# A change to a kernel

A Trainium2 kernel in Tile. Each change is traced through the code before it is run; then its result is given, and at the end why.

## The inputs

From the reference program:

~~~python
D_MODEL = 1024
BATCH = 1
SEQ = 1024
DEPTH = 2
N_A_LAYERS = DEPTH // 2
N_B_LAYERS = DEPTH - N_A_LAYERS
CONV_WIDTH = 31
FOX_HEADS = 16
FOX_HEAD_DIM = D_MODEL // FOX_HEADS
MEM_LEN = 256
MEM_HEADS = 4
MEM_HEAD_DIM = D_MODEL // MEM_HEADS
D_FF = 4 * D_MODEL
Q_BLOCK = 128
RMS_EPS = 1e-6
LN_EPS = 1e-5
kernel_name = "yoco_conformer_fox_hybrid"
_drawn_inputs = setup_inputs
def setup_inputs(seed: int = 0) -> dict:
    key = jax.random.key(seed)
    ks = iter(jax.random.split(key, 40))
    def nrm(shape, scale):
        return jax.random.normal(next(ks), shape, jnp.float32) * scale
    def gain(shape):
        return 1.0 + nrm(shape, 0.05)
    D = D_MODEL
    return {
        "x": nrm((BATCH, SEQ, D), 1.0),
        "mem": nrm((BATCH, MEM_LEN, D), 1.0),
        "norm_mix_g": gain((DEPTH, D)),
        "norm_mem_g": gain((DEPTH, D)),
        "norm_memsrc_g": gain((DEPTH, D)),
        "norm_ff_g": gain((DEPTH, D)),
        "mem_wq": nrm((DEPTH, D, D), D ** -0.5),
        "mem_wk": nrm((DEPTH, D, D), D ** -0.5),
        "mem_wv": nrm((DEPTH, D, D), D ** -0.5),
        "mem_wo": nrm((DEPTH, D, D), 0.5 * D ** -0.5),
        "ff_w1": nrm((DEPTH, D, D_FF), D ** -0.5),
        "ff_w2": nrm((DEPTH, D_FF, D), 0.5 * D_FF ** -0.5),
        "conv_pw1_w": nrm((N_A_LAYERS, D, 2 * D), D ** -0.5),
        "conv_pw1_b": nrm((N_A_LAYERS, 2 * D), 0.02),
        "conv_dw_w": nrm((N_A_LAYERS, CONV_WIDTH, D), CONV_WIDTH ** -0.5),
        "conv_dw_b": nrm((N_A_LAYERS, D), 0.02),
        "conv_ln_g": gain((N_A_LAYERS, D)),
        "conv_ln_b": nrm((N_A_LAYERS, D), 0.02),
        "conv_pw2_w": nrm((N_A_LAYERS, D, D), 0.5 * D ** -0.5),
        "conv_pw2_b": nrm((N_A_LAYERS, D), 0.02),
        "kv_norm_g": gain((D,)),
        "kvf_w": nrm((D, 2 * D + FOX_HEADS), D ** -0.5),
        "fgate_b": 3.0 + nrm((FOX_HEADS,), 0.5),
        "fox_wq": nrm((N_B_LAYERS, D, D), D ** -0.5),
        "fox_wo": nrm((N_B_LAYERS, D, D), 0.5 * D ** -0.5),
        "final_norm_g": gain((D,)),
    }
def setup_inputs(seed=0):
    import zlib
    import numpy as np
    out = dict(_drawn_inputs(seed))
    spreads = {}
    factors = {'norm_mix_g': 3.057,
     'norm_mem_g': 8.0,
     'norm_memsrc_g': 8.0,
     'conv_pw1_b': 7.631,
     'conv_dw_b': 4.435,
     'conv_ln_g': 3.036,
     'conv_ln_b': 8.0,
     'kv_norm_g': 6.351}
    for name, (base, spread) in spreads.items():
        noise = np.random.default_rng([zlib.crc32(name.encode()), seed]).standard_normal(out[name].shape)
        drawn = base * np.exp(spread * noise) if base else spread * noise
        out[name] = __import__('jax').numpy.asarray(drawn.astype(out[name].dtype))
    for name, factor in factors.items():
        out[name] = (out[name] * factor).astype(out[name].dtype)
    return out
~~~

## The kernel

This version passes the check below. Parts that the changes do not touch are left out, as marked.

~~~python
import math
from contextlib import ExitStack, contextmanager
from functools import partial
from collections import defaultdict, deque
from itertools import chain
import concourse.bass as bass
import concourse.tile as tile
from concourse import mybir
from concourse._compat import with_exitstack
from concourse.masks import make_causal_mask, make_identity
F32 = mybir.dt.float32
F32R = mybir.dt.float32r
AF = mybir.ActivationFunctionType
ALU = mybir.AluOpType
AX = mybir.AxisListType
PSUM = bass.MemoryType.PSUM
P = 128
D = 1024
S = 1024
NCH = D // P
HALF = 512
MEM = 256
MEM_HEADS = 4
FF = 4096
FFC = 1024
HEADS = 16
HD = 64
TAPS = 31
PAD = TAPS - 1
SMALL_FIRST = 4000
PROJECT_STEPS = 3
DELAYS = (3, 1)
HALVES = (slice(0, HALF), slice(HALF, S))
SEVEN = ("a11", "a12", "s2", "s1", "s3", "s4", "a22")
SEVEN_TURN = ("a11", "a12", "s2", "s3", "s1", "a22", "s4")
SEVEN_LAST = ("a11", "a12", "s2", "s1", "s4", "s3", "a22")
ENDING_FIRST = ("a11", "a12", "s2", "s1")
WEIGHT = {"a11": "b11", "a12": "b21", "s2": "t2", "s3": "t3", "s1": "t1", "a22": "t4", "s4": "b22"}
SUM = {"a11": 0, "a12": 0, "s2": 1, "s3": 1, "a22": 1, "s1": 2, "s4": 2}
SPLIT_FIRST = ("a11", "a12")
AHEAD = 4
ROWS = ((slice(0, HD), slice(HD, P)), (slice(HD, P), slice(0, HD)))
RMS_EPS = 1e-6
LN_EPS = 1e-5
COLS = {}
# ... lines 46 to 53 left out
NCOLS = _n
class Halves:
    def __init__(self, pool):
        self.tiles = [
            [pool.tile([P, HALF], F32, name=f"x{c}{t}") for t in range(2)] for c in range(NCH)
        ]
    def __getitem__(self, index):
        _, c, sl = index
        t = sl.start // HALF
        return self.tiles[c][t][:, sl.start - t * HALF : sl.stop - t * HALF]
@with_exitstack
def trunk(ctx, tc, a, out):
    nc = tc.nc
    act, dve, pool, pe = nc.scalar, nc.vector, nc.gpsimd, nc.tensor
    const = ctx.enter_context(tc.tile_pool(name="const", bufs=1))
    wp = ctx.enter_context(tc.tile_pool(name="w", bufs=2))
    dram = ctx.enter_context(tc.tile_pool(name="dram", bufs=1, space=bass.MemoryType.DRAM))
    par = const.tile([P, NCOLS], F32, name="par")
    nc.sync.dma_start(par, a["par"])
    ident = const.tile([P, P], F32, name="ident")
    make_identity(nc, ident)
    mean_col = const.tile([P, 1], F32, name="mean_col")
    dve.memset(mean_col, 1.0 / D)
    mhalf = const.tile([P, 8], F32, name="mhalf")
    dve.memset(mhalf, -0.5)
    def col(name, i):
        return par[:, COLS[name] + i : COLS[name] + i + 1]
    @contextmanager
    def in_order(engines=None):
        traced = nc.cur_bb.bb.instructions
        last = traced[-1]
        yield
        start = next(k for k in reversed(range(len(traced))) if traced[k] is last) + 1
        before = {}
        for i in traced[start:]:
            if engines and i.engine not in engines:
                continue
            if i.engine in before:
                tc.add_manual_dep(
# ... lines 93 to 98 left out
    def open_x():
        xp = xpool.enter_context(tc.tile_pool(name="x", bufs=1, side="right", reuse_waits="tile"))
        return Halves(xp)
    def load_x(x, src, sl):
        for c in range(NCH):
            nc.sync.dma_start(x[:, c, sl], src[:, c, sl])
    X = open_x()
    nrm = ctx.enter_context(tc.tile_pool(name="nrm", bufs=2))
    opool = ctx.enter_context(tc.tile_pool(name="ops", bufs=8))
    ps = ctx.enter_context(tc.tile_pool(name="ps", bufs=2, space=PSUM))
    def bank(p):
        return p.tile([P, HALF], F32, name="mm", tag="mm")
    def banks(n):
        return tc.tile_pool(name="pm", bufs=n, space=PSUM, reuse_waits="tile")
    def low(lo, src, hi):
        dve.tensor_tensor(lo, src, hi.bitcast(F32), op=ALU.subtract)
    def split(hi, lo, src):
        act.copy(hi, src)
        low(lo, src, hi)
    def token_mean(*accs):
        nb = accs[0].shape[-1] // P
        t = bank(ps)
        means = [t[:, i * nb : (i + 1) * nb] for i in range(len(accs))]
        for m, acc in zip(means, accs):
            for b in range(nb):
                pe.matmul(m[:, b : b + 1], acc[:, b * P : (b + 1) * P], mean_col, start=True, stop=True)
        return means
    def spread(v):
        nb = v.shape[-1]
        r = bank(ps)
        with tc.high_priority(offset=SMALL_FIRST):
            for b in range(nb):
                pe.matmul(
                    r[:, b * P : (b + 1) * P], v[:, b : b + 1].to_broadcast([P, P]), ident,
                    start=True, stop=True,
                )
        return r[:, : nb * P]
    def sum_of_squares(chunks):
        n = chunks[0].shape[-1]
        acc = nrm.tile([P, HALF], F32, name="acc", tag="t", bufs=4)[:, :n]
        for c, ch in enumerate(chunks):
            if c == 0:
                act.activation(acc, ch, AF.Square)
            else:
                sq = nrm.tile([P, HALF], F32, name="t", tag="t", bufs=4)[:, :n]
                act.activation(sq, ch, AF.Square)
                dve.tensor_tensor(acc, acc, sq, op=ALU.add)
        return acc
    def add_squares(acc, ch):
        sq = nrm.tile([P, HALF], F32, name="sq", tag="t", bufs=4)
        act.activation(sq, ch, AF.Square)
        if acc is None:
            return sq
        dve.tensor_tensor(acc, acc, sq, op=ALU.add)
        return acc
    def inverse_rms(chunks, eps):
        acc = sum_of_squares(chunks)
        with tc.high_priority(offset=SMALL_FIRST):
            return rms_of_sums([acc], eps)
    def rms_of_sums(accs, eps, name="r"):
        m, *rest = token_mean(*accs)
        nb = m.shape[-1]
        v = nrm.tile([P, 4], F32, name="v")[:, :nb]
        dve.tensor_scalar(v, m, eps, None, op0=ALU.add)
        for x in rest:
            dve.tensor_tensor(v, x, v, op=ALU.add)
        r = nrm.tile([P, 4], F32, name=name)[:, :nb]
        pool.tensor_tensor(r, v, mhalf[:, :nb], op=ALU.pow)
        return r
    def rmsnorm_split(tiles, chunks, gain=None, rb=None):
# ... lines 169 to 172 left out
        for c, ch in enumerate(chunks):
            t = nrm.tile([P, HALF], F32, name="h", tag="t", bufs=4)[:, :n]
# ... lines 175 to 184 left out
    def operand_tile(p):
        return p.tile([P, 2, 2, HALF], F32R, name="op", tag="op")
    def operands():
        return [
            [t[:, i].rearrange("p h n -> p (h n)") for i in range(2)]
            for t in (operand_tile(opool) for _ in range(NCH))
        ]
    def normalize(hs, gain, sl, rb=None):
        rmsnorm_split(
            [[y[:, sl] for y in h] for h in hs], [X[:, c, sl] for c in range(NCH)], gain, rb
        )
    def weights(src, gain=None):
        return loaded(raw_weights(src), gain)
    def raw_weights(src):
        raw = wp.tile([P, NCH, P], F32, name="raw", tag="raw", bufs=2)[:, :, : src.shape[-1]]
        nc.sync.dma_start(raw, src)
        return raw
    def loaded(raw, gain=None):
        n = raw.shape[-1]
        if gain:
            g = par[:, COLS[gain] : COLS[gain] + NCH].unsqueeze(2).to_broadcast([P, NCH, n])
            dve.tensor_tensor(raw, raw, g, op=ALU.mult)
        wh = wp.tile([P, NCH, P], F32R, name="wh", tag="wh")[:, :, :n]
        wl = wp.tile([P, NCH, P], F32R, name="wl", tag="wl")[:, :, :n]
        split(wh, wl, raw)
        return wh, wl
    def passes(a, b):
        return ((a[0], b[0]),) if len(a) == 1 else ((a[1], b[0]), (a[0], b[1]), (a[0], b[0]))
    def product(out_ps, terms):
        terms = [p for t in terms for p in passes(*t)]
        for i, (x, y) in enumerate(terms):
            pe.matmul(out_ps, x, y, start=i == 0, stop=i == len(terms) - 1)
    def by_weights(w, hs, sl):
        return [
            ([x[:, k, :] for x in w], [x[:, sl] for x in hs[k]]) for k in range(len(hs))
        ]
    def linear(pm, get, n, hs, evac, sls=HALVES):
        for m in range(n):
            w = get(m)
            for sl in sls:
                t = bank(pm)
                product(t, by_weights(w, hs, sl))
                evac(m, sl, t)
    def linear_by_halves(pm, get, n, hs, evac):
        for sl in HALVES:
            linear(pm, get, n, hs, evac, (sl,))
    def add_to_x(m, sl, t):
        dve.tensor_tensor(X[:, m, sl], t, X[:, m, sl], op=ALU.add)
    def conv_layer(pm, prep):
        with tc.tile_pool(name="conv", bufs=2) as cp:
# ... lines 235 to 237 left out
            def padded():
                u = cp.tile([P, 2, (PAD + S) // 2], F32, name="u")
                pool.memset(u[:, :, : PAD // 2], 0.0)
                return u
            pairs = tap_sums(cp)
            def layer_norm(s, acc):
                nm = nrm.tile([P, 4], F32, name="nm")
# ... lines 245 to 247 left out
                C = [X[:, m, HALVES[s]] for m in range(NCH)]
# ... lines 249 to 255 left out
            def add_x(m, sl, t):
                x = nrm.tile([P, HALF], F32, name="x", tag="t", bufs=4)
                nc.sync.dma_start(x, a["xT"][:, m, sl])
                dve.scalar_tensor_tensor(
                    X[:, m, sl], t, col("pw2_b", m), x, op0=ALU.add, op1=ALU.add
                )
            def gate_weights(m):
                return [weights(a["pw1"][2 * m + j]) for j in (1, 0)]
# ... lines 264 to 270 left out
            acc = [cp.tile([P, HALF], F32, name=f"acc{s}", bufs=1) for s in range(2)]
# ... lines 272 to 291 left out
            def get(m):
                if m in (3, 5):
                    split_ahead(*(("wk", "kv"), ("fox_wq", "mix1"))[m // 4])
                return weights(a["pw2"][m])
            linear(pm, get, NCH, ss, add_x)
    fox_first = {}
    def split_ahead(name, gain):
        parts = fox_first[name] = [dram.tile([P, NCH, P], F32, name=f"{name}{x}") for x in "hl"]
        for d, w in zip(parts, weights(a[name][0], gain)):
            nc.sync.dma_start(d, w.bitcast(F32))
    def gated_unit(pm, cp, m, ws, hs, u, sl):
        sg = cp.tile([P, HALF], F32, name="sg")
# ... lines 304 to 314 left out
    def tap_sums(cp):
        n = TAPS // 2
        w = par[:, COLS["dw_w"] : COLS["dw_w"] + NCH * TAPS].rearrange("p (m t) -> p m t", m=NCH)
        sums = cp.tile([P, NCH, n + 1], F32, name="sums", bufs=1)
        dve.tensor_copy(sums[:, :, n : n + 1], w[:, :, 2 * n :])
        two = w[:, :, : 2 * n].rearrange("p m (t s) -> p m t s", s=2)
        dve.tensor_tensor(sums[:, :, :n], two[:, :, :, 0], two[:, :, :, 1], op=ALU.add)
        return sums
    def convolve(cp, m, u, sums):
        n, k = S // 2, TAPS // 2
        even, odd = u[:, 0, :], u[:, 1, :]
        d0 = cp.tile([P, n + k], F32, name="d0")
        d1 = cp.tile([P, n + k - 1], F32, name="d1")
        dve.tensor_tensor(d0, even[:, : n + k], odd[:, : n + k], op=ALU.subtract)
        dve.tensor_tensor(d1, even[:, 1 : n + k], odd[:, : n + k - 1], op=ALU.subtract)
        both = cp.tile([P, n], F32, name="both")
# ... lines 331 to 346 left out
    mats = [
        (
            dram.tile([P, NCH, D], F32, name=f"mqk{layer}"),
            dram.tile([NCH, P, NCH, P], F32, name=f"mvo{layer}"),
# ... lines 351 to 355 left out
    def prep_pools(n):
        with tc.tile_pool(name="prep", bufs=2) as pp, tc.tile_pool(name="pps", bufs=n, space=PSUM) as pq:
            yield pp, pq
    def memory_matrices(pp, pq, layer):
        wq, wk, wv, wo = (a[f"mem_{n}{layer}"] for n in ("wq", "wk", "wv", "wo"))
        ad, vd = mats[layer]
        def get(src):
            raw = pp.tile([P, NCH, P], F32, name="praw", bufs=3)
            nc.sync.dma_start(raw, src)
            return raw
        mem = pp.tile([P, NCH, MEM], F32, name="mem", bufs=1)
        nc.sync.dma_start(mem, a["memT"])
        if layer == 0:
            r = inverse_rms([mem[:, c, :] for c in range(NCH)], RMS_EPS)
            rt = const.tile([P, MEM // P], F32, name="mem_r")
            rs = const.tile([P, MEM], F32, name="mem_rs")
# ... lines 372 to 374 left out
        for h in range(MEM_HEADS):
            kv = []
            for w, n in ((wk, "kt"), (wv, "vt")):
# ... lines 378 to 381 left out
                o = pp.tile([P, 2, MEM], F32, name=n, bufs=1)
# ... lines 383 to 394 left out
            for j in range(2):
                x = get(wq[h, j])
                for g in range(2):
                    t = bank(pq).rearrange("p (f m) -> p f m", f=2)
                    o = pp.tile([P, 4, P], F32, name="o").rearrange("p (f b) n -> p f (b n)", f=2)
# ... lines 400 to 409 left out
            for j in range(2):
                x = get(wo[h, j])
                for mc in range(2):
# ... lines 413 to 420 left out
                    o = pp.tile([P, 4, P], F32, name="o")
# ... lines 422 to 429 left out
    def mem_attention(layer):
        ad, vd = mats[layer]
        with (
            banks(4) as pm,
            tc.tile_pool(name="mps", bufs=2, space=PSUM, reuse_waits="tile") as pq,
            tc.tile_pool(name="mp", bufs=1) as pp,
            tc.tile_pool(name="mt", bufs=2) as tp,
        ):
            A = operands()
            for c in range(NCH):
                raw = wp.tile([P, NCH, P], F32, name="raw", tag="raw", bufs=2)
                nc.sync.dma_start(raw.rearrange("p k n -> p (k n)"), ad[:, c, :])
                split(*A[c], raw.rearrange("p k n -> p (k n)"))
            def scores(xs, sc, blk):
                scale = sc[:, blk : blk + 1]
                for g in range(2):
# ... lines 446 to 453 left out
                    p = tp.tile([P, HALF], F32, name="p", bufs=3)
                    mx = tp.tile([P, 2], F32, name="mx")
                    dve.reduce_max(mx, s.rearrange("p (h m) -> p h m", h=2), axis=AX.X)
                    nb = tp.tile([P, 2], F32, name="nb")
                    dve.tensor_scalar(nb, mx, scale, -1.0, op0=ALU.mult, op1=ALU.mult)
                    rs = tp.tile([P, 2], F32, name="rs")
# ... lines 460 to 469 left out
            def transposed(pt, blk, g, p):
                t = bank(pq)
                for i in range(4):
                    pe.transpose(t[:, i * P : (i + 1) * P], p[:, i * P : (i + 1) * P], ident)
                split(
                    *(x[:, 4 * g : 4 * g + 4, blk * P : (blk + 1) * P] for x in pt),
                    t.rearrange("p (k q) -> p k q", k=4),
                )
# ... lines 478 to 480 left out
            for sl in HALVES:
                scs.append(tp.tile([P, 16], F32, name="sc")[:, :4])
                r = inverse_rms([X[:, c, sl] for c in range(NCH)], RMS_EPS)
                dve.tensor_scalar(scs[-1], r, 1.0 / math.sqrt(D // MEM_HEADS), None, op0=ALU.mult)
            for sl, sc in zip(HALVES, scs):
                sums = None
                pt = [pp.tile([P, NCH, HALF], F32R, name=f"pt{x}") for x in "hl"]
                probs = [[x[:, k, :] for x in pt] for k in range(NCH)]
                xs = [[pp.tile([P, HALF], F32R, name=f"xs{x}{c}") for x in "hl"] for c in range(NCH)]
# ... lines 490 to 502 left out
                for m in range(NCH):
                    w, t = early[m] if m < len(early) else (weights(vd[m]), bank(pq))
                    rest = slice(half if m < len(early) else 0, HALF)
                    product(t[:, rest], by_weights(w, probs, rest))
                    add_to_x(m, sl, t)
# ... lines 508 to 512 left out
    def mlp(layer, firsts_r, seconds, copy=None, ending=None):
        w1, w2 = a[f"ff_w1{layer}"], a[f"ff_w2{layer}"]
        xs = dram.tile([P, NCH, S], F32, name=f"xs{layer}")
        UP = FF // 256
        ud = {
            x: dram.tile([P, 2, UP, HALF] if x in SPLIT_FIRST else [P, UP, HALF], F32, name=f"u{x}{layer}")
# ... lines 519 to 522 left out
        urgent, before, after = defaultdict(list), defaultdict(list), defaultdict(list)
        tags = ("wh", "wl", "raw")
        with (
            tc.tile_pool(name="more", bufs=6, reuse_waits="tile") as more,
            tc.tile_pool(name="mw", bufs=2, reuse_waits="tile") as pw,
            banks(6) as pm,
        ):
            def operand(x):
                ts = [operand_tile(opool if x in ENDING_FIRST else more) for _ in range(2)]
                return [(t[:, 0, i, :], t[:, 1, i, :]) for t in ts for i in range(2)], ts
            raw_tiles = [
                [pw.tile([P, NCH, P], F32, name=f"r{i}{j}", bufs=1) for j in range(2)] for i in range(2)
            ]
            def load_raw(g, j):
                if g < UP:
                    src = w1[g // 4 * 8 + g % 4 + 4 * j]
                else:
                    src = w2[(g - UP) // 4, g % 4 + 4 * j]
                r = raw_tiles[g % 2][j]
                nc.sync.dma_start(r, src)
                for i in range(2):
                    raws[g, f"b{i + 1}{j + 1}"] = r[:, 4 * i : 4 * i + 4, :]
            def combine(g, name):
                x, y = {"t1": ("b12", "b11"), "t2": ("b22", "t1"), "t3": ("b22", "b12"), "t4": ("b21", "t2")}[name]
                t = raws[g, "b12"] if name == "t3" else pw.tile([P, 4, P], F32, name="t", bufs=5)
                (dve if g in (2, 3, UP, UP + 1) else pool).tensor_tensor(t, raws[g, x], raws[g, y], op=ALU.subtract)
                raws[g, name] = t
            def fetch_high(n):
                w = wp.tile([P, NCH, P], F32R, name="w", tag=tags[len(highs) % 3], bufs=2)
                highs[n] = w[:, :4, :], w[:, 4:, :]
                act.copy(highs[n][0], raws[steps[n][:2]])
            def fetch_low(n):
                hi, lo = fetched[n] = highs[n]
                low(lo, raws[steps[n][:2]], hi)
            steps, again = [], {}
            for g in (1, 0):
                steps += [
                    (g, b, x, (g, c), pm)
                    for b, x, c in (("b11", "a11", "c11"), ("b21", "a12", "c11"), ("b12", "a11", "c12"), ("b22", "a12", "c12"))
                ]
            seconds_of = (("b11", "a21", "c21"), ("b12", "a21", "c22"), ("b21", "a22", "c21"), ("b22", "a22", "c22"))
            for b, x, c in seconds_of:
                again[len(steps)] = {"b11": 4, "b21": 5, "b12": 6, "b22": 7}[b]
                steps.append((0, b, x, (0, c), pm))
            for b, x, c in (seconds_of[k] for k in (0, 2, 1, 3)):
                steps.append((1, b, x, (1, c), ps))
            base = {}
            for g in range(2, 2 * UP, 2):
                base[g] = len(steps)
                for x in {UP - 2: SEVEN_TURN, UP: SEVEN, 2 * UP - 2: SEVEN_LAST}.get(g, SEVEN):
                    steps += [(g + i, WEIGHT[x], x, (g + i, SUM[x]), pm) for i in range(2)]
            end = base[2 * UP - 2] + 14
            fetches = [n for n in range(len(steps)) if n not in again]
            last_of = {s[3]: n for n, s in enumerate(steps)}
            def at(n, f, *args):
                before[n].append(partial(f, *args))
            def at_once(n, f, *args):
                urgent[n].append(partial(f, *args))
            def at_end(n, f, *args):
                after[n].append(partial(f, *args))
            def store_x(t):
                for c in range(NCH):
                    nc.sync.dma_start(xs[:, c, HALVES[t]], X[:, c, HALVES[t]])
            def normalized(c, t, rb, names):
                for k, x in zip((c, c + 4), names):
                    v = X[:, k, HALVES[t]]
                    dve.scalar_tensor_tensor(v, v, col(f"ff{layer}", k), rb, op0=ALU.mult, op1=ALU.mult)
                    act.copy(acts[x][c][0], v)
            def lows(c, t, names):
                for k, x in zip((c, c + 4), names):
                    hi, lo = acts[x][c]
                    low(lo, X[:, k, HALVES[t]], hi)
            second = {}
            def sum_second(c):
                (a11, y), (a12, z) = ([X[:, k, sl] for sl in HALVES] for k in (c, c + 4))
                for out, x1, op_, x2 in (
                    (z, y, ALU.add, z), (y, a11, ALU.subtract, y), (a11, z, ALU.subtract, a11), (a12, a12, ALU.subtract, a11),
                ):
                    dve.tensor_tensor(out, x1, x2, op=op_)
            def chunk_second(c):
                if c < 4:
                    normalized(c, 1, second["rb"], ("a21", "a22"))
                if c:
                    lows(c - 1, 1, ("a21", "a22"))
            def place(x, c):
                k, t = {"s1": (c + 4, 1), "s3": (c, 1), "s2": (c, 0), "s4": (c + 4, 0)}[x]
                return X.tiles[k][t]
            def highs_of_sums(c, names):
                for x in names:
                    act.copy(acts[x][c][0], place(x, c))
            def lows_of_sums(c, names):
                for x in names:
                    hi, lo = acts[x][c]
                    low(lo, place(x, c), hi)
                    free.append(place(x, c))
            def mean_second():
                second["r"] = rms_of_sums([seconds], RMS_EPS)
            def spread_second():
                second["rb"] = spread(second["r"])
            def open_operand(x):
                acts[x] = operand(x)[0]
            at_end(0, mean_second)
            at_end(1, spread_second)
            at(1, store_x, 1)
            for c in range(5):
                at(2 + c, chunk_second, c)
            for c in range(4):
                at(7 + 2 * c, sum_second, c)
                at(8 + 2 * c, highs_of_sums, c, ("s2", "s3"))
                at(9 + 2 * c, lows_of_sums, c, ("s2", "s3"))
                at(15 + c // 2, highs_of_sums, c, ("s1",))
                at(16 + c // 2, lows_of_sums, c, ("s1",))
            at(16, open_operand, "s4")
            for c in range(4):
                at(17 + c // 2, highs_of_sums, c, ("s4",))
                at(18 + c // 2, lows_of_sums, c, ("s4",))
            at(4, load_raw, 2, 0)
            at(5, load_raw, 2, 1)
            at(10, load_raw, 3, 0)
            at(12, load_raw, 3, 1)
            for g, b in base.items():
                late = g == UP
                if g > 2:
                    for i in range(2):
                        at(b - 13, load_raw, g + i, 0)
                        at(b - 6 + i + 2 * late, load_raw, g + i, 1)
                for i in range(2):
                    for t in ("t1", "t2"):
                        at(b - 2 + 2 * i if late else b - 1 if g + i == 3 else b - 4, combine, g + i, t)
                    at(b + i if late or g == 2 else b - 1, combine, g + i, "t3")
                at(b, combine, g, "t4")
                at(b + 1, combine, g + 1, "t4")
            uses = {}
            def tile_of(g, x):
                u[g, x] = free.popleft()
                uses[g, x] = 2 if x in SPLIT_FIRST else 1
                return u[g, x]
            def used(g, x):
                uses[g, x] -= 1
                if not uses[g, x]:
                    free.append(u.pop((g, x)))
            def squared_relu(v, src=None):
                act.activation(v, v if src is None else src, AF.Relu)
                act.activation(v, v, AF.Square)
            def rows(n):
                g, _, x, key, _ = steps[n]
                t = sums[key]
                m = u.get((g, "a21"))
                if x == "a11":
                    act.copy(tile_of(g, "a21"), t)
                elif x == "a12":
                    act.activation(tile_of(g, "a11"), t, AF.Relu)
                else:
                    q = {"s2": "a12", "s4": "a12", "s3": "a22", "s1": "a22", "a22": "a21"}[x]
                    v = u.get((g, q))
                    if v is None:
                        dve.tensor_tensor(tile_of(g, q), t, m, op=ALU.add)
                    else:
                        dve.tensor_tensor(v, t, v, op=ALU.add)
            def squares(n):
                g, _, x, key, _ = steps[n]
                order = [s[2] for s in steps[base[g - g % 2] : base[g - g % 2] + 14 : 2]]
                if x == "a12":
                    act.activation(u[g, "a11"], u[g, "a11"], AF.Square)
                elif x in ("s4", "a22", max(("s1", "s3"), key=order.index)):
                    squared_relu(u[g, {"s4": "a12", "a22": "a21"}.get(x, "a22")])
            def store(g, x):
                nc.sync.dma_start(ud[x][:, g, :], u[g, x])
                used(g, x)
            parts, hi_tiles = {}, {}
            TURN = ((UP - 2, "a12"), (UP - 1, "a12"))
            def high_inner(g, x):
                if (g, x) in TURN:
                    hi_tiles[g, x] = free.popleft()
                    hi = hi_tiles[g, x].bitcast(F32R)
                else:
                    hi = nrm.tile([P, HALF], F32R, name="uh", tag="t", bufs=4)
                parts[g, x] = hi, nrm.tile([P, HALF], F32R, name="ul", tag="t", bufs=4)
                act.copy(parts[g, x][0], u[g, x])
            def low_inner(g, x):
                hi, lo = parts.pop((g, x))
                low(lo, u[g, x], hi)
                for i, y in enumerate((hi, lo)):
                    nc.sync.dma_start(ud[x][:, i, g, :], y.bitcast(F32))
                if (g, x) in TURN:
                    free.append(hi_tiles.pop((g, x)))
                used(g, x)
            def split_inner_at(n, g, x):
                at(n, high_inner, g, x)
                at(n + 1, low_inner, g, x)
            def inner_sums(g, names, eng):
                for x in names:
                    x1, op_, x2 = {
                        "s1": ("a21", ALU.add, "a22"), "s2": ("s1", ALU.subtract, "a11"),
                        "s3": ("a11", ALU.subtract, "a21"), "s4": ("a12", ALU.subtract, "s2"),
                    }[x]
                    y1, y2 = u[g, x1], u[g, x2]
                    if x == "s3":
                        u[g, x], uses[g, x] = u.pop((g, "a21")), 1
                    else:
                        tile_of(g, x)
                    eng.tensor_tensor(u[g, x], y1, y2, op=op_)
                if "s4" in names:
                    for x in SPLIT_FIRST:
                        used(g, x)
            def store_rest(g):
                for x in ("a22", "s1", "s2", "s3", "s4"):
                    store(g, x)
            def first_outputs(g, names, square):
                for c in names:
                    x = "a" + c[1:]
                    if square:
                        act.activation(u[g, x], u[g, x], AF.Square)
                    else:
                        act.activation(tile_of(g, x), sums[g, c], AF.Relu)
            NEW = ("s1", "s2", "s3", "s4")
            at_end(15, first_outputs, 1, ("c11", "c12"), False)
            at(17, first_outputs, 1, ("c21", "c22"), False)
            at(18, first_outputs, 0, ("c11", "c12"), False)
            at(18, first_outputs, 1, ("c11", "c12", "c21", "c22"), True)
            at(19, first_outputs, 0, ("c21", "c22"), False)
            at(20, first_outputs, 0, ("c11", "c12", "c21", "c22"), True)
            for g, n in ((1, 20), (0, 23)):
                at(n, inner_sums, g, NEW, pool)
                at(n + 2, store_rest, g)
            for n, g, x in (
                (20, 1, "a11"), (21, 1, "a12"), (22, 0, "a11"), (23, 0, "a12"), (24, 2, "a11"), (25, 3, "a11"),
            ):
                split_inner_at(n, g, x)
            for g, b in base.items():
                if g >= UP:
                    continue
                last = g + 2 == UP
                for i in range(2):
                    for n in range(b + i, b + 14, 2):
                        at_once(n + 1, rows, n)
                        at_end(n + 1, squares, n)
                    if g > 2:
                        split_inner_at(b + 5 + i, g + i, "a11")
                    split_inner_at(b + (14 if last else 13) + i, g + i, "a12")
                    if not last:
                        at(b + 15 + i, inner_sums, g + i, NEW, pool)
                        at(b + 17 + 2 * i, store_rest, g + i)
                    else:
                        at(b + 13 + i, inner_sums, g + i, NEW[:2], dve)
                        at(b + 15 + i, inner_sums, g + i, NEW[2:], dve)
                        at(b + 16 + i, store_rest, g + i)
            back = {}
            def load_back(c, t):
                back[c, t] = nrm.tile([P, HALF], F32, name="x", tag="t", bufs=4)
                nc.sync.dma_start(back[c, t], xs[:, c, HALVES[t]])
            def add_back(c, t):
                v = X[:, c, HALVES[t]]
                pool.tensor_tensor(v, v, back[c, t], op=ALU.add)
            inner = {}
            def load_inner(f, x):
                inner[f, x], ts = operand(x)
                for j, t in enumerate(ts):
                    k = slice(4 * f + 2 * j, 4 * f + 2 * j + 2)
                    if x in SPLIT_FIRST:
                        for i in range(2):
                            nc.sync.dma_start(t[:, i].bitcast(F32), ud[x][:, i, k, :])
                    else:
                        nc.sync.dma_start(t[:, 1].bitcast(F32), ud[x][:, k, :])
                        inner[f, x, j] = t
            def high_of_inner(f, x, j):
                t = inner[f, x, j]
                act.copy(t[:, 0], t[:, 1].bitcast(F32))
            def low_of_inner(f, x, j):
                t = inner[f, x, j]
                low(t[:, 1], t[:, 1].bitcast(F32), t[:, 0])
            def add_first(g):
                for c, h in ((g + 4, 0), (g + 4, 1), (g, 1)):
                    c = X[:, c, HALVES[h]]
                    pool.tensor_tensor(c, c, firsts[g], op=ALU.add)
            def copy_first(g, n):
                firsts[g] = nrm.tile([P, HALF], F32, name="m", tag="t", bufs=4)
                act.copy(firsts[g], sums[steps[n][3]])
            def add_rows(n):
                g, _, x, key, _ = steps[n]
                f, g = (g - UP) // 4, g % 4
                c, h = {
                    "a12": (g, 0), "s2": (g + 4, 0), "s3": (g + 4, 1), "s1": (g + 4, 1), "a22": (g, 1), "s4": (g + 4, 0),
                }[x]
                v = X[:, c, HALVES[h]]
                if not f and x not in ("s4", "s3"):
                    free.remove(X.tiles[c][h])
                if f or x in ("s4", "s3"):
                    dve.tensor_tensor(v, sums[key], v, op=ALU.add)
                elif x == "a12":
                    act.copy(v, sums[key])
                else:
                    dve.tensor_tensor(v, sums[key], firsts[g], op=ALU.add)
                if f == 3 and copy is not None and x in ("a12", "s4", "s3", "a22"):
                    nc.sync.dma_start(copy[:, c, HALVES[h]], v)
            for f in range(4):
                lb = base[UP + 4 * f - 2]
                for k, x in enumerate(SEVEN if f else SEVEN_TURN):
                    at(lb + 2 * k + 2, load_inner, f, x)
                late = f == 0
                for x, ns in (
                    ("s2", (10, 12) if late else (8, 10)), ("s1", (14, 15) if late else (12, 13)), ("s3", (17, 18) if late else (16, 17)),
                    ("s4", (20, 21) if late else (19, 20)), ("a22", (22, 23)),
                ):
                    for j, n in enumerate(ns):
                        at(lb + n, high_of_inner, f, x, j)
                        at(lb + n + 1, low_of_inner, f, x, j)
            b = base[UP]
            for n in range(b, len(steps)):
                g, x = steps[n][0], steps[n][2]
                if x == "a11":
                    at_once(n + 1, copy_first, g % 4, n)
                    if g >= UP + 4:
                        at(n + 1, add_first, g % 4)
                else:
                    at_once(n + (({"a12": 4, "s2": 3}.get(x, 1)) if g < UP + 2 else 1), add_rows, n)
            for i in range(2 * NCH):
                at(b + 30 + 3 * i, load_back, i // 2, i % 2)
                at(b + 32 + 3 * i, add_back, i // 2, i % 2)
            accs, squared, apart = {}, {}, (3, 1) if ending is None else None
            def square(c, t):
                q = nrm.tile([P, HALF], F32, name="sq", tag="t", bufs=4)
                act.activation(q, X[:, c, HALVES[t]], AF.Square)
                if t in accs:
                    squared[c, t] = q
                else:
                    accs[t] = q
            def add_square(c, t):
                if (c, t) in squared and (c, t) != apart:
                    dve.tensor_tensor(accs[t], accs[t], squared[c, t], op=ALU.add)
            def mean_first():
                second["r"] = rms_of_sums([accs[0]], RMS_EPS)
            b = end - 14
            for t, c, n in (
                (0, 0, 1), (0, 4, 2), (0, 1, 3), (0, 5, 4), (0, 2, 5), (0, 3, 6), (1, 0, 7), (1, 1, 7), (1, 4, 8), (1, 5, 9),
                (0, 6, 9), (0, 7, 10), (1, 6, 11), (1, 7, 12), (1, 2, 13), (1, 3, 14),
            ):
                at(b + n, square, c, t)
                at(b + n + (n < 9), add_square, c, t)
            at_end(b + 10, mean_first)
            at_end(b + 11, spread_second)
            def begin_next():
                for n, f in ending(lambda: second["rb"]):
                    at(end - n, f)
            if ending is not None:
                at(b + 10, begin_next)
            with in_order():
                store_x(0)
                for g in (1, 0):
                    for j in range(2):
                        load_raw(g, j)
                rb = spread(firsts_r)
                for x in ("a11", "a12", "a21", "a22", "s2", "s3", "s1"):
                    open_operand(x)
                for c in range(5):
                    if c < 4:
                        normalized(c, 0, rb, ("a11", "a12"))
                    if c:
                        lows(c - 1, 0, ("a11", "a12"))
                for n in fetches[:AHEAD]:
                    fetch_high(n)
                    fetch_low(n)
                    if n == 1:
                        add_squares(seconds, X[:, NCH - 1, HALVES[1]])
                for n in range(len(steps) + 1):
                    for f in chain(urgent[n], before[n]):
                        f()
                    for m, done, f in ((n + AHEAD + 1, highs, fetch_high), (n + AHEAD, fetched, fetch_low)):
                        while len(done) < len(fetches) and fetches[len(done)] <= m:
                            f(fetches[len(done)])
                    if n < len(steps):
                        g, _, x, key, p = steps[n]
                        first = key not in sums
                        if first:
                            sums[key] = bank(p)
                        ops = acts[x] if g < UP else inner[(g - UP) // 4, x]
                        w = fetched[again.get(n, n)]
                        terms = [q for k in range(4) for q in passes([y[:, k, :] for y in w], ops[k])]
                        for i, (y, z) in enumerate(terms):
                            pe.matmul(
                                sums[key], y, z, start=first and i == 0,
                                stop=n == last_of[key] and i == len(terms) - 1, skip_group_check=True,
                            )
                    for f in after[n]:
                        f()
        return second["rb"], [accs[1]] + [q for k, q in squared.items() if k == apart]
    def start_fox(rb, hs, ws):
        h = {}
        def load(name, x):
            w = wp.tile([P, NCH, P], F32R, name=f"w{x}", tag=f"w{x}")
            nc.sync.dma_start(w.bitcast(F32), fox_first[name]["hl".index(x)])
            if x == "h":
                ws.append([w])
            else:
                ws[-1].append(w)
        def first(c):
            if c == 0:
                hs.extend(operands())
            h[c] = nrm.tile([P, HALF], F32, name="h", tag="t", bufs=4)
            dve.tensor_tensor(h[c], X[:, c, HALVES[0]], rb(), op=ALU.mult)
            act.copy(hs[c][0][:, HALVES[0]], h[c])
        def second(c):
            hi, lo = (y[:, HALVES[0]] for y in hs[c])
            low(lo, h.pop(c), hi)
        todo = [(first, 0)]
        for c in range(1, NCH):
            todo += [(first, c), (second, c - 1)]
        todo.append((second, NCH - 1))
        at = [2] * 4 + [1] * 4 + [0] * (len(todo) - 8)
        loads = ((4, "wk", "h"), (4, "wk", "l"), (2, "fox_wq", "h"), (1, "fox_wq", "l"))
        return [(n, partial(load, w, x)) for n, w, x in loads] + [(n, partial(*f)) for n, f in zip(at, todo)]
    def fox_layer(xd, hs, ws, seconds):
        nonlocal X, xpool
        cd = dram.tile([HEADS, S], F32, name="cd")
        od = dram.tile([NCH, P, S], F32, name="od")
        rd = [dram.tile([2, 8, P], F32, name=f"rd{m}") for m in range(NCH)]
        early = {}
        with (
            banks(4) as pm,
            tc.tile_pool(name="fs", bufs=2, space=PSUM, reuse_waits="tile") as p2,
        ):
            with in_order({mybir.EngineType.PE, mybir.EngineType.DVE, mybir.EngineType.Activation}):
                wf = nrm.tile([P, NCH, 3 * HEADS], F32R, name="wf2", bufs=1)
                dve.memset(wf.bitcast(F32), 0.0)
                raw = nrm.tile([P, NCH, HEADS], F32, name="wf", tag="t", bufs=4)
                nc.sync.dma_start(raw, a["wf"])
                g = par[:, COLS["kv"] : COLS["kv"] + NCH].unsqueeze(2).to_broadcast([P, NCH, HEADS])
                dve.tensor_tensor(raw, raw, g, op=ALU.mult)
                split(wf[:, :, :HEADS], wf[:, :, 2 * HEADS :], raw)
                for i, w in enumerate(ws):
                    early[i] = bank(pm)
                    product(early[i], by_weights(w, hs, HALVES[0]))
                    if i == 0:
                        r = rms_of_sums(seconds, RMS_EPS)
                rb = spread(r)
                early["gate"] = bank(pm)
                gate_product(early["gate"], wf, hs, HALVES[0])
                normalize(hs, None, HALVES[1], rb)
                ws.append(weights(a["wv"][0], gain="kv"))
            xpool.close()
            xpool = ExitStack()
            with tc.tile_pool(name="fa", bufs=2) as bp:
                attend(bp, p2, pm, ws, wf, hs, early, cd, od, rd)
        hs = operands()
        def outputs(m, sl):
            if m < NCH - 1:
                o = nrm.tile([P, HALF], F32, name="o", tag="t", bufs=4)
                nc.sync.dma_start(o, od[m, :, sl])
            else:
                o = divided(dve, od, rd, m, sl)
            split(*(x[:, sl] for x in hs[m]), o)
        def get(m):
            return weights(a["fox_wo"][m])
        def add_first(m, sl, t):
            add_to_x(m, sl, t)
            if m < NCH // 2:
                for k in (2 * m, 2 * m + 1):
                    outputs(k, HALVES[1])
            else:
                for k in (2 * m - NCH, 2 * m + 1 - NCH):
                    nc.sync.dma_start(X[:, k, HALVES[1]], xd[:, k, HALVES[1]])
        for m in range(NCH):
            outputs(m, HALVES[0])
        X = open_x()
        load_x(X, xd, HALVES[0])
        with banks(6) as pm:
            linear(pm, get, NCH, hs, add_first, HALVES[:1])
            linear(pm, get, NCH, hs, add_to_x, HALVES[1:])
    def divided(engine, od, rd, m, sl):
        o = nrm.tile([P, HALF], F32, name="o", tag="t", bufs=4)
        nc.sync.dma_start(o, od[m, :, sl])
        r = nrm.tile([P, HALF], F32, name="ri", tag="t", bufs=4)
        for i in range(2):
            blocks = rd[m][i : i + 1, sl.start // P : sl.stop // P, :]
            nc.sync.dma_start(
                r[i * HD : (i + 1) * HD, :], blocks.rearrange("h b q -> h (b q)").to_broadcast([HD, HALF])
            )
        engine.tensor_tensor(o, o, r, op=ALU.mult)
        return o
    def gate_product(t, wf, hs, sl):
        for k in range(NCH):
            for i, x in enumerate(hs[k]):
                pe.matmul(t[: 3 * HEADS, :], wf[:, k, :], x[:, sl], start=k + i == 0, stop=k + i == NCH)
    def attend(bp, p2, pm, ws, wf, hs, early, cd, od, rd):
        mask = bp.tile([P, P], F32, name="mask", bufs=1)
        make_causal_mask(nc, mask, mask_val=1e30)
        tiles = {}
        project = projections(bp, ws, hs, tiles, early)
        gates = forget_gates(bp, wf, hs, cd, early)
        next(gates)
        while len(tiles) < 2:
            next(project)
            next(gates, None)
        late = []
        def inverse_sums(pair, rs):
            dve.reciprocal(rs, rs)
            t = bank(pm)[:16, :P]
            pe.transpose(t, rs, ident)
            o = nrm.tile([P, HALF], F32, name="ro", tag="t", bufs=4)[:16, :P]
            act.copy(o, t)
            act.dma_start(rd[pair].rearrange("h b q -> (h b) q"), o)
        def run(late):
            later = []
            for n, f in late:
                if n == 0:
                    f = f()
                    if f:
                        later.append((DELAYS[1], f))
                else:
                    later.append((n - 1, f))
            return later
        for head in range(HEADS):
            cj = bp.tile([P, S], F32, name="cj")
            nc.sync.dma_start(cj, cd[head : head + 1, :].to_broadcast([P, S]))
            if head % 2 == 0:
                rs = bp.tile([P, 16], F32, name="rs")
            for b in range(8):
                while head not in tiles:
                    next(project)
                k = head % 2 * 8 + b
                x = attention_scores(bp, p2, tiles[head], b, cj, mask, rs[:, k : k + 1])
                late.append((DELAYS[0], partial(attention_transposes, bp, pm, tiles[head], head, b, x, od)))
                late = run(late)
                for _ in range(3):
                    next(project, None)
                if head >= 2 and head % 2 == 0 and b in (5, 7):
# ... lines 1049 to 1057 left out
    def forget_gates(bp, wf, hs, cd, early):
        fb = bp.tile([HEADS, 32], F32, name="fb", bufs=1)[:, :1]
        nc.sync.dma_start(fb, a["fb"])
        z, e, w = (bp.tile([P, S], F32, name="x", bufs=DELAYS[0] + 1)[:HEADS, :] for _ in range(3))
        cn = bp.tile([P, S], F32, name="cj")[:HEADS, :]
# ... lines 1063 to 1085 left out
        yield
        dve.scalar_tensor_tensor(z, z, 0.0, cn, op0=ALU.min, op1=ALU.subtract)
        yield
        dve.tensor_tensor_scan(cn, z, z, 0.0, op0=ALU.add, op1=ALU.bypass)
        nc.sync.dma_start(cd, cn)
    def projections(bp, ws, hs, tiles, early):
# ... lines 1092 to 1094 left out
        for j, (pair, _, _, put) in enumerate(order):
            if put is put_keys:
                ks = [bp.tile([P, S], F32R, name=f"kh{i}") for i in range(2)]
                kl = [bp.tile([P, S], F32R, name=f"kl{i}", tag="kl", bufs=3) for i in range(2)]
                for i, (_, other) in enumerate(ROWS):
                    pool.memset(kl[i][other, :].bitcast(F32), 0.0)
                qs = [bp.tile([P, S], F32R, name=f"qs{i}") for i in range(2)]
                vs = [bp.tile([P, 8, P], F32R, name=f"vs{i}", bufs=1) for i in range(2)]
            to = {put_keys: (ks, kl), put_queries: (qs,), put_values: (vs,)}[put]
            w = ws.pop(0)
            if 1 < j < len(order) - 1:
                p, src, gain, _ = order[j + 1]
                ws.append(weights(src[p], gain=gain))
            for sl in HALVES:
                if j < 2 and sl.start == 0:
                    t = early[j]
                else:
                    t = bank(ps)
                    terms = [p for x in by_weights(w, hs, sl) for p in passes(*x)]
                    for n, (x, y) in enumerate(terms):
                        pe.matmul(t, x, y, start=n == 0, stop=n == len(terms) - 1)
                        if n == 8 and late:
                            late.pop()()
# ... lines 1118 to 1126 left out
    def put_keys(bp, sl, t, ks, kl):
        for i, (mine, other) in enumerate(ROWS):
            split(ks[i][mine, sl], kl[i][mine, sl], t[mine, :])
            nc.sync.dma_start(ks[i][other, sl].bitcast(F32), ks[i][mine, sl].bitcast(F32))
    def put_queries(bp, sl, t, qs):
        q = bp.tile([P, HALF], F32, name="q", tag="qv")
        act.activation(q, t, AF.Copy, scale=-1.0 / math.sqrt(HD))
        for i, (mine, other) in enumerate(ROWS):
            split(qs[i][mine, sl], qs[i][other, sl], q[mine, :])
    def put_values(bp, sl, t, vs):
        v = bp.tile([P, HALF], F32, name="v", tag="qv")
        act.copy(v, t)
        def transposed():
            t = bank(ps)
            for j in range(4):
                pe.transpose(t[:, j * P : (j + 1) * P], v[:, j * P : (j + 1) * P], ident)
            t4 = t.rearrange("p (b h d) -> p b h d", b=4, h=2)
            for i in range(2):
                o = vs[i][:, sl.start // P : sl.stop // P, :]
                split(o[:, :, :HD], o[:, :, HD:], t4[:, :, i, :])
        return transposed
    def attention_scores(bp, p2, tiles, b, cj, mask, rs):
        kh, kl, qs, _, _ = tiles
        n = (b + 1) * P
        x = bp.tile([P, S], F32, name="x", bufs=DELAYS[0] + 1)
        qb = qs[:, b * P : (b + 1) * P]
        mn = 3e38
        for j in range(0, n, HALF):
            sl = slice(j, min(j + HALF, n))
            last = sl.stop == n
            s = bank(p2)[:, : sl.stop - j]
# ... lines 1158 to 1161 left out
            m = bp.tile([P, 1], F32, name=f"mn{j}", bufs=4)
            dve.tensor_tensor_reduce(x[:, sl], s, cj[:, sl], 1.0, mn, ALU.add, ALU.min, m)
            mn = m
        act.activation(x[:, :n], x[:, :n], AF.Exp, bias=mn, scale=-1.0, accum_out=rs)
        return x
    def attention_transposes(bp, pm, tiles, head, b, x, od):
# ... lines 1168 to 1170 left out
        if qi == 0:
            groups[b] = [
                [bp.tile([P, 4, 2 * P], F32R, name=f"pt{x}", bufs=3) for x in "hl"] for _ in range(0, nk, 4)
            ]
        pts = groups[b - qi]
        for g, pt in enumerate(pts):
            w = min(4, b + 1 - 4 * g)
            if w <= 0:
                continue
# ... lines 1180 to 1187 left out
    def attention_output(bp, pm, vs, pts, nk, head, b, od):
# ... lines 1189 to 1194 left out
        ol = bp.tile([HD, 2 * P], F32, name="ol")
# ... lines 1196 to 1204 left out
    xd = dram.tile([P, NCH, S], F32, name="xd")
# ... lines 1206 to 1209 left out
    for sl in HALVES:
# ... lines 1211 to 1214 left out
        if others:
            rs = nrm.tile([P, HALF], F32, name="rs", tag="t", bufs=4)
            act.copy(rs, rb)
        for c in range(NCH):
            y = X[:, c, sl]
            if c < len(others):
                pool.tensor_tensor(y, y, rs, op=ALU.mult)
            else:
# ... lines 1223 to 1227 left out
    def features(v):
        return np.asarray(v).reshape(-1, P).T
    def pieces(w, kc=8, width=P):
        w = np.asarray(w)
        k, n = w.shape
        v = w.reshape(k // (kc * P), kc, P, n // width, width).transpose(0, 3, 2, 1, 4)
        return np.ascontiguousarray(v[0] if v.shape[0] == 1 else v)
    def by_head(w):
        v = np.asarray(w).reshape(MEM_HEADS, 2, P, 2, 4, P).transpose(0, 3, 2, 1, 4, 5)
        return np.ascontiguousarray(v.reshape(MEM_HEADS, 2, P, NCH, P))
# ... lines 1238 to 1266 left out
def kernel(**inputs):
# ... lines 1268 to 1272 left out
    args = {
        n: nc.dram_tensor(f"in_{n}", v.shape, mybir.dt.from_np(v.dtype), kind="ExternalInput").ap()
        for n, v in arr.items()
    }
    out = nc.dram_tensor("out_y", (P, NCH, S), F32, kind="ExternalOutput").ap()
# ... lines 1278 to 1283 left out
~~~

## The check

Each version is built for the chip and then run in the instruction-level simulator with its race detector on. The run must end, and the outputs must be finite and agree with the reference within bounds. A version can fail by a data race, a semaphore race, a deadlock, NaN or inf, wrong values, a read of memory that it has not written, or a refusal by the build. The simulator fills memory that was never written with NaN and refuses most reads of bytes that still belong to an earlier tile. Tile gives a tile its slot at its first write; tiles of one tag take their slots in the order in which the code first writes them, while other ready work may be reordered; a deadlock over slots is found when the kernel is built.

## Change 1, to the kernel above

~~~diff
--- before.py
+++ after.py
@@ -756,7 +756,10 @@
                 for i in range(2):
                     for n in range(b + i, b + 14, 2):
                         at_once(n + 1, rows, n)
-                        at_end(n + 1, squares, n)
+                        if n + 1 == base[UP]:
+                            at(n + 2, squares, n)
+                        else:
+                            at_end(n + 1, squares, n)
                     if g > 2:
                         split_inner_at(b + 5 + i, g + i, "a11")
                     split_inner_at(b + (14 if last else 13) + i, g + i, "a12")
@@ -887,7 +890,9 @@
                 for n in range(len(steps) + 1):
                     for f in chain(urgent[n], before[n]):
                         f()
+                    most = base[UP] + AHEAD if 0 <= n - base[UP] < 2 else len(steps)
                     for m, done, f in ((n + AHEAD + 1, highs, fetch_high), (n + AHEAD, fetched, fetch_low)):
+                        m = min(m, most)
                         while len(done) < len(fetches) and fetches[len(done)] <= m:
                             f(fetches[len(done)])
                     if n < len(steps):
~~~

### Trace

1. Hunk by hunk.
   - Hunk 1: in the `base` loop for `g < UP`, the callback `squares` for the `n` with `n + 1 == base[UP]` moves from `after[n + 1]` to `before[n + 2]`. It touches one `u` tile, a half of X, on ScalarE.
   - Hunk 2: adds `most` and `m = min(m, most)`. During two trips it caps `fetch_high` and `fetch_low`, which touch tags wh/wl/raw (2 slots each), `raws`, and the `t` tiles of `pw` (5 slots).

2. Numbers. `UP` is 16. The opening lists 8 + 4 + 4 = 16 steps, so `base[2]` = 16 and `base[g]` = 16 + 7(g-2). Thus `base[14]` = 100, `base[16]` = 114, `base[18]` = 128, `base[30]` = 212 and len(steps) = 226. Only n = 113 meets the condition (g=14, i=1, `range(101, 114, 2)`). By `SEVEN_TURN` its step is (15, b22, "s4"), so the moved call is `squared_relu(u[15, "a12"])`, now in `before[115]`. First groups, such as n = 17 of g = 2, keep `at_end`.

3. Does any reader see `u[15, "a12"]` before it is squared? `rows(113)` adds into it in `urgent[114]`. `split_inner_at(b + 14 + i, ...)` gives `high_inner(15, "a12")` in `before[115]` and `low_inner` in `before[116]`. Within the i=1 trip, the loop over n appends `squares` first and `split_inner_at` follows, so list order is square, then copy. `inner_sums(15, NEW[:2])` at 114 reads a21, a22 and a11 only; `NEW[2:]`, whose s4 reads a12, is at 116. The append order closes this.

4. Could the tile have left `u` by 115? a12 has two uses, spent by `low_inner` at 116 and by the s4 sums at 116. `squares` itself neither pops nor appends to `free`, so every `popleft` and `free.remove` gets the same tile as before.

5. ScalarE now meets `copy_first(0, 114)` (urgent 115) before the square. Can that close a cycle? The copy waits for step 114's matmuls and an nrm "t" slot. Step 114 needs weights fetched by trip 113 and a11 inner tiles loaded at 102 from `ud` columns 0..3, written long before. Its bank follows (14, 0), whose readers are earlier. The tag's earlier tiles, from 105 to 107, do not wait for the square. `ul` of group 14 is first written at 115 and that of 15 at 116, after the copies. No edge leads from step 114 back to `squares(113)`.

6. Fetch cap by hand. Trip 113: highs to 118, lows to 117. Trip 114: `most` = 118; no high, low 118. Trip 115: nothing. Trip 116: highs 119, 120, 121, then lows 119, 120. Trip 117: high 122, low 121, the old pace. Step 119 reads `fetched[119]` three trips later. At the tail, min(n+5, 226) drops nothing, since the last fetch is 225.

7. Slots of the weights: six in rotation by `len(highs) % 3`, unchanged. At 116, 119, 120 and 121 take the places of 113, 114 and 115, whose matmuls are already traced. No wait falls on a later step.

8. Is a raw overwritten before a delayed read? Steps 119, 120, 121 read t2(17), t1(16), t1(17). `load_raw(18, 0)` and `load_raw(19, 0)` at 115 overwrite b11/b21, read by steps 114–117, whose lows ended at 113; t4(17), which also reads b21, is earlier in `before[115]`. The second halves load at 122 and 123. t3(17) in place at 115 touches b12, not a `t` tile.

9. The five `t` slots: t1(16), t2(16) at 112; t1(17), t2(17), t4(16) at 114; t4(17) at 115 is a sixth, on VectorE because g is `UP + 1`. Does the delay hold its slot? t2(16) is last read by t4(16) and by `fetch_low(118)`, both at 114, which the cap of 118 still allows. So a slot is free ahead of t4(17). A cap of 117 would have pushed that read behind it. The next `t` tile, t1(18), comes at 124, after lows 119–121 at 116–117.

10. VectorE at 116: `low_inner(15)` and the s3/s4 sums precede low 119. They wait for ScalarE's square and copy, traced before high 119. Step 115's own weights are ready, so `copy_first(1, 115)` cannot wait on them. `in_order` is partly left out; its visible part chains traced instructions per engine, and every producer checked is traced before its consumer.

11. Values do not change: same operands, same arithmetic, only later. The riskiest new access is t4(17)'s slot while fetches are held back, closed by `most = base[UP] + AHEAD` keeping low 118 in trip 114. No fault was found, so the forecast is a pass.

Verdict before the run: it passes the check (chance of passing: 94 in 100).

### Result

The version passed the check. It also gave the right result on a Trainium2 chip.

## Why change 1 passed

A near version deadlocked:

~~~text
DeadlockException: Deadlock detected!
Tile t_7548 (needed by I-7549, InstTensorTensor from kernel.py::548) is waiting for a slot of tag 't' (without tag= or offset=, a tile's tag is its name) of pool 'mw' (bufs=5); all of that tag's slots are held by t_7468, t_7470, t_7515, t_7517, t_7519.
If the tiles on a line above must be live at the same time, raise bufs= for their tag or give some of them another tag.
  line 1280, in kernel: with tile.TileContext(nc) as tc:
~~~

From that version to this one:

~~~diff
--- before.py
+++ after.py
@@ -757,5 +757,8 @@
                     for n in range(b + i, b + 14, 2):
                         at_once(n + 1, rows, n)
-                        at_end(n + 1, squares, n)
+                        if n + 1 == base[UP]:
+                            at(n + 2, squares, n)
+                        else:
+                            at_end(n + 1, squares, n)
                     if g > 2:
                         split_inner_at(b + 5 + i, g + i, "a11")
@@ -888,5 +891,5 @@
                     for f in chain(urgent[n], before[n]):
                         f()
-                    most = base[UP] + 3 + max(0, n - base[UP]) if abs(n - base[UP]) < 2 else len(steps)
+                    most = base[UP] + AHEAD if 0 <= n - base[UP] < 2 else len(steps)
                     for m, done, f in ((n + AHEAD + 1, highs, fetch_high), (n + AHEAD, fetched, fetch_low)):
                         m = min(m, most)
~~~

The tightest place is tag `t` of pool `mw`, with `bufs=5`. Around `base[UP]` = 114, `combine` fills it with t1 and t2 of group 16 in trip 112, then t1 and t2 of group 17 and t4 of group 16 in trip 114. In `before[115]`, t4 of group 17 is the sixth. The first of the five to come free is t2 of group 16. Its last readers are t4 of group 16 and `fetch_low(118)`, since step 118 is "s2" of group 16. With `most = base[UP] + AHEAD` = 118, trip 114 still issues that low, ahead of t4 of group 17.

The near version's formula gives 117 in trips 113 and 114 and 118 in trip 115. High and low of 118 then follow `before[115]`. On VectorE the sixth tile waits for a slot that only a later instruction releases.

The message fits: `t_7468`, `t_7470`, `t_7515`, `t_7517` and `t_7519` hold the slots, and `t_7548` waits. Matching them to the six tiles by order is likely, since the message names no group. The rule comes from the code and the message: a tile must not wait for a slot whose last reader is queued behind it. `in_order` is partly left out; its visible part adds dependencies between instructions of one engine. Moving `squares` touches no tile of this tag; that move alone is not run.

The trace in hindsight. Step 9 decided it: it names the sixth tile, `fetch_low(118)` as the late reader of t2(16), and "A cap of 117 would have pushed that read behind it", which is the near version's value in trips 113 and 114. The recount agrees: bases 100, 114, 128 and 212, 226 steps, highs to 118 in trip 113, nothing fetched in trip 115, and highs 119 to 121 with lows 119 and 120 in trip 116. Step 10 leans on the partly left-out `in_order` and says so. The pass, in the simulator and on the chip, settles the doubts of steps 5 and 10 about a cycle for this version.

To carry over. When a change delays weight fetches in a kernel that keeps each engine's order, list the tiles live in each small tag at that trip and check that the read freeing a slot is still traced before the next tile's first write.
